# A change to a kernel

A Trainium2 kernel in raw Bass. Each change is traced through the code before it is run; then its result is given, and at the end why.

## The inputs

From the reference program:

~~~python
D_MODEL = 1024
BATCH = 1
SEQ = 512
DEPTH = 1
D_CONV = D_MODEL // 2
CONV_WIDTH = 31
M_INNER = D_MODEL // 2
M_HEADS = 4
M_HEAD_DIM = M_INNER // M_HEADS
QK_CONV_WIDTH = 4
CHUNK = 64
N_GROUPS = 4
E_PER_GROUP = 8
N_EXPERTS = N_GROUPS * E_PER_GROUP
TOP_K = 2
D_EXPERT = D_MODEL // 2
EXPERT_ROWS = 128
RMS_EPS = 1e-6
LN_EPS = 1e-5
IN_WIDTHS = (D_CONV, D_CONV, M_INNER, M_INNER, M_INNER, M_INNER, M_HEADS, M_HEADS, D_MODEL, D_MODEL)
D_IN = 2 * D_CONV + 4 * M_INNER + 2 * M_HEADS + 2 * D_MODEL
DEPTH_2 = 2
N_A_LAYERS = DEPTH_2 // 2
N_B_LAYERS = DEPTH_2 - N_A_LAYERS
A_HEADS = 8
A_DK = 128
A_DV = 128
A_CONV = 4
A_CHUNK = 64
A_QK = A_HEADS * A_DK
A_V = A_HEADS * A_DV
A_IN = 2 * A_QK + 2 * A_V + 2 * A_HEADS
B_HEADS = 16
B_KV_HEADS = 4
B_GROUP = B_HEADS // B_KV_HEADS
B_DH = 64
B_WINDOW = 128
B_BLOCK = 128
FFN_DIM = 2816
FFN_CONV = 3
EPS = 1e-6
_drawn_inputs = setup_inputs
def setup_inputs(seed=0):
    out = dict(first_inputs(seed))
    for name, value in second_inputs(seed + 1).items():
        if name != "x":
            out[name + "_2"] = value
    return out
def setup_inputs(seed=0):
    import zlib
    import numpy as np
    out = dict(_drawn_inputs(seed))
    spreads = {}
    factors = {'g_norm1': 6.671,
     'conv_dw_b': 5.256,
     'conv_ln_g': 8.0,
     'conv_ln_b': 6.669,
     'qk_conv_b': 7.338,
     'm_norm_g': 8.0,
     'g_norm2': 3.239,
     'b_rg': 8.0,
     'b_re': 8.0,
     'kv_norm_2': 3.631,
     'kv_b_2': 3.668,
     'b_norm_2': 6.147,
     'b_b_q_2': 8.0,
     'b_b_o_2': 9.834,
     'f_conv_b_2': 2.992,
     'b_sinks_2': 7.7}
    for name, (base, spread) in spreads.items():
        noise = np.random.default_rng([zlib.crc32(name.encode()), seed]).standard_normal(out[name].shape)
        drawn = base * np.exp(spread * noise) if base else spread * noise
        out[name] = __import__('jax').numpy.asarray(drawn.astype(out[name].dtype))
    for name, factor in factors.items():
        out[name] = (out[name] * factor).astype(out[name].dtype)
    return out
~~~

## The kernel

This version passes the check below. Parts that the changes do not touch are left out, as marked.

~~~python
from contextlib import ExitStack
import numpy as np
import concourse.bass as bass
from concourse import mybir
ALU = mybir.AluOpType
ACT = mybir.ActivationFunctionType
AX = mybir.AxisListType.X
F32 = mybir.dt.float32
F32R = mybir.dt.float32r
I32 = mybir.dt.int32
P = 128
D = 1024
T = 512
KD = D // P
NT = T // P
# ... lines 16 to 19 left out
QTAPS = 4
MH = 4
E = 32
NG = 4
# ... lines 24 to 32 stand in the diff
AH = 16
HD = 64
KVH = 4
FF = 2816
# ... lines 37 to 45 left out
    NVEC += _w
ROWS = [("b_router", NG + E), ("a_gate", 2 * DH), ("kv_b_v", 256), ("sinks", AH)]
ROFF, NROW = {}, 0
for _n, _w in ROWS:
# ... lines 50 to 56 stand in the diff
    NCST += _w
UNITS1 = [f"in{i}" for i in range(10)] + ["conv_out", "m_out", "w_out0", "w_out1"]
UNITS2 = ([f"a_in{i}" for i in range(8)] + ["a_out0", "a_out1"] + [f"up0_{i}" for i in range(FU)]
          + [f"down0_{i}" for i in range(6)] + ["kv", "w_q0", "w_q1", "w_o0", "w_o1"]
# ... lines 61 to 63 left out
UIDX = {n: i for i, n in enumerate(UNITS)}
# ... lines 65 to 100 left out
def build(nc, xt_in, wada, wall, wexp, w_if, w_router, w_ab, vecs, rows, b_if, cst_in, ints, att_bias, out_t):
# ... lines 102 to 105 left out
    with ctx:
# ... lines 107 to 109 left out
        def S(name):
            if name not in sems:
                sems[name] = ctx.enter_context(nc.semaphore(name))
            return sems[name]
        PS = ctx.enter_context(nc.psum_tensor("PS", [P, 8, 512], F32))
# ... lines 115 to 127 left out
        A = sb("A", [P, 59, 512])
# ... lines 129 to 140 left out
        def C(name):
            w = dict(CONSTS)[name]
            return cst[:, COFF[name]:COFF[name] + w]
# ... lines 144 to 146 left out
        ident, ones = C("ident"), C("ones")
# ... lines 148 to 152 left out
        both = sb("both", [P, NG + E])
# ... lines 154 to 157 left out
        blki = sb("blki", [1, 2 * PAIRS_ALL + 1], I32)
        used_r = [0]
        def carve(*dims):
            n = int(np.prod(dims))
            v = A[:, 48:59, :].rearrange("p a b -> p (a b)")[:, used_r[0]:used_r[0] + n]
            used_r[0] += n
            if len(dims) == 2:
                return v.rearrange("p (a b) -> p a b", b=dims[1])
            if len(dims) == 3:
                return v.rearrange("p (a b c) -> p a b c", b=dims[1], c=dims[2])
            return v
        lg = carve(NT, NG + E)
        rs = [carve(NT) for _ in range(14)]
        r4 = [carve(NT, NG) for _ in range(3)]
# ... lines 172 to 178 stand in the diff
        posi = sb("posi", [P, 2, NT], I32)
        rstdT = sb("rstdT", [P, NT])
        wab = sb("wab", [P, KD, 2 * DH])
# ... lines 182 to 212 left out
        o_sum, o_std = [sb(f"o_{n}", [P, NT, DH]) for n in ("sum", "std")]
        l_sum = [A[:, u, :] for u in (24, 25, 26, 27, 28, 29, 54, 55, 56, 57, 58)] + [rstd[:]] + [A[:, u, :] for u in (24, 25, 26, 27)]
        g_last = ab[:, :, 0:DH]
# ... lines 216 to 226 stand in the diff
                if first <= u and u + n <= first + size:
                    return v[:, u - first:u - first + n, :]
        PRODUCTS = 5
        def m_done(i, step):
            return PRODUCTS * i + (step + 1)
        def rwait(eng, sem, value):
            eng.wait_ge(sem, value)
            eng.sem_inc(S("waits"), 1)
        def doubles(eng):
            eng.wait_ge(S("blocks"), 1)
            return eng.value_load(blki[0:1, 2 * PAIRS_ALL:2 * PAIRS_ALL + 1], min_val=DOUBLES_MIN, max_val=DOUBLES_MAX)
# ... lines 238 to 288 left out
        def _(sp):
# ... lines 290 to 323 left out
            def gate_of(q, j, e):
                sp.dma_start(moe_gate[q][j], e[:, 0].rearrange("a p k n -> p (a k) n")).then_inc(S(f"wg{q}{j}"), 16)
            def up_of(j, e):
                sp.dma_start(moe_up[j], e[:, 1].rearrange("a p k n -> p (a k) n")).then_inc(S(f"wu{j}"), 16)
            def down_of(j, e):
                sp.dma_start(moe_dn[j], e[:, 2].rearrange("a p k n -> p (a k) n")).then_inc(S(f"wd{j}"), 16)
# ... lines 330 to 334 left out
            up_of(1, wexp[1:2])
            sp.wait_ge(S("mm"), UNIT_USED["w_out0"])
            gate_of(1, 0, wexp[2:3])
            sp.wait_ge(S("mm"), UNIT_USED["w_out1"])
            down_of(0, wexp[0:1])
            gate_of(1, 1, wexp[3:4])
            for t in range(NT):
                sp.wait_ge(S("ht_ev"), t + 1)
                sp.dma_start(f_tok[t * P:(t + 1) * P, :], A[:, 40 + 2 * t:42 + 2 * t, :].rearrange("p a b -> p (a b)")).then_inc(S("f_tok"), 16)
            sp.wait_ge(S("logits"), 2)
            down_of(1, wexp[1:2])
# ... lines 346 to 370 stand in the diff
                sp.dma_start(ring[:, u % 2], wall[u]).then_inc(S(f"unit{u % 2}"), 16)
            for j in range(2):
                rwait(sp, S(f"sc{j}"), 32 * n + 16 * NT)
            rwait(sp, S("m_pc"), 2 * PRODUCTS * n)
# ... lines 375 to 379 left out
            def load_up(layer):
# ... lines 381 to 383 left out
                with sp.Fori(0, (FU - 3) // 2) as i:
                    for j in range(2):
                        sp.wait_ge(S("mm"), 8 * i + UNIT_USED[UNITS[u0 + j]])
                        sp.dma_start(ring[:, (u0 + j) % 2], wall[bass.ds(2 * i + u0 + 2 + j, 1)].rearrange("a p k n -> p (a k) n")).then_inc(S(f"unit{(u0 + j) % 2}"), 16)
# ... lines 388 to 406 left out
        def _(pe):
# ... lines 408 to 603 left out
            pe.wait_ge(S("asg"), 1)
            every = asg[2].rearrange("p a b -> p (a b)")
            mm(PS[:, 7, 0:NT * E], ones, every, start=True, stop=True)
            mm(PS[:, 6, 0:NT * E], C("tri_strict"), every, start=True, stop=True).then_inc(S("rank"), 1)
            n = doubles(pe)
            pe.wait_ge(S("ht_ev"), NT)
            def rows_T(count):
                for j in range(2):
                    pe.wait_ge(S(f"xg{j}"), count)
                for k in range(KD):
# ... lines 614 to 620 stand in the diff
                    for j in range(2):
                        last = mm(PS[HALF * j:HALF * (j + 1), bank, :], x_main[:, k // 4, (k % 4) * P + HALF * j:(k % 4) * P + HALF * (j + 1)],
                                  w[j][:, k, :], start=k == 0, stop=k == KD - 1)
                last.then_inc(S("m_pc"), 1)
            rows_T(16)
            with pe.Fori(0, n) as d:
                for q in range(2):
                    for j in range(2):
                        pe.wait_ge(S(f"wg{q}{j}"), 16 * d + 16)
                    pe.wait_ge(S("m_x"), 4 * d + (2 * q + 1))
                    main_of(3, moe_gate[q])
                    for j in range(2):
                        pe.wait_ge(S(f"wu{j}"), 32 * d + 16 * (q + 1))
                    main_of(4, moe_up)
# ... lines 635 to 654 stand in the diff
                    for j in range(2):
                        pe.wait_ge(S(f"wd{j}"), 32 * d + 16 * (q + 1))
                    for half in range(2):
                        for k in range(4):
                            for j in range(2):
                                last = mm(PS[HALF * j:HALF * (j + 1), 6 + half, :], hT_main[:, k * P + HALF * j:k * P + HALF * (j + 1)],
                                          moe_dn[j][:, 4 * half + k, :], start=k == 0, stop=k == 3)
# ... lines 662 to 672 stand in the diff
                for k in range(KD):
                    last = nc.tensor.transpose(PS[:, k, t * P:(t + 1) * P], A[:, 16 + 2 * t + k // 4, (k % 4) * P:(k % 4 + 1) * P], ident)
                    if t == NT - 1:
# ... lines 676 to 776 left out
            def row_sums(c):
                heads(6 * (c % 2), lambda hd: dl[1][:, c, hd:hd + 1].broadcast_to([P, P]), lambda hd: C("tri_incl")).then_inc(S("d_gc"), 1)
# ... lines 779 to 973 left out
        def _(act):
            a_ = nc.scalar.activation
            chain = [0]
            def link(ins):
                chain[0] += 1
                ins.then_inc(S("act"), 1)
                act.wait_ge(S("act"), chain[0])
# ... lines 981 to 983 left out
            def norm(n, between=()):
# ... lines 985 to 998 left out
                inv_sqrt(token_scale if n == 3 else rstd[:], PS[:, NORM_BANK[n], :], 0, 1.0 / (QUARTER * D if n in GROUPED else D)).then_inc(S("std"), 1)
            act.wait_ge(S("small"), 32)
            act.wait_ge(S("eps"), 5)
            a_(sil_rows[:, :, 0:1], V("c", 0, KD).rearrange("p (a b) -> p a b", b=1), ACT.Silu).then_inc(S("eps"), 1)
            a_(silc[:], V("c", 0, KD), ACT.Silu).then_inc(S("eps"), 1)
            norm(0)
            def ada_rows_out(a):
                act.wait_ge(S("ada_row"), a + 1)
                a_(ada_sums(a), PS[:, ada_bank(a), :], ACT.Copy).then_inc(S("ada_ev"), 1)
            def w_hi_in(p):
                if p < PIECES_IN:
# ... lines 1010 to 1013 left out
                    a_(in_hi(p), ring[:, g % 2, :, j * P:(j + 1) * P], ACT.Copy).then_inc(S("w_hi"), 1)
            for a in range(4):
                ada_rows_out(a)
            for k in range(KD):
                act.wait_ge(S("h"), k + 1)
                a_(x_r[:, k, :], h[:, k, :], ACT.Copy).then_inc(S("h_hi"), 1)
# ... lines 1020 to 1029 left out
            for g in range(10):
                for j in range(4):
# ... lines 1032 to 1036 left out
                    a_(A[:, 4 * g + j, :], PS[:, 4 * (g % 2) + j, :], ACT.Copy if g in (0, 2, 3, 4) else ACT.Sigmoid).then_inc(S("ev_act"), 1)
                    if g == 0 and j == 0:
                        ada_rows_out(5)
                    if p == 36:
                        act.wait_ge(S("gT_mm"), 1)
                        a_(A[:, 16:20, :], PS[:, 0:4, :], ACT.Copy).then_inc(S("ev_act"), 1)
                    if p == 37:
                        for n, m in enumerate(HEAD_ORDER):
                            act.wait_ge(S("qk_cv"), n + 1)
                            a_(A[:, 44 + m, :], A[:, 44 + m, :], ACT.Silu).then_inc(S("qk"), 1)
# ... lines 1047 to 1054 left out
            def out_w_hi(q):
# ... lines 1056 to 1058 left out
                    act.wait_ge(S("mm"), out_tile(q - 4))
                a_(out_hi(q), ring[:, slot, ks, cols], ACT.Copy).then_inc(S("w_hi"), 1)
            def last_w_hi(p):
# ... lines 1062 to 1065 left out
                a_(in_hi(p), ring[:, slot, :, (p % 4) * P:(p % 4 + 1) * P], ACT.Copy).then_inc(S("w_hi"), 1)
            act.wait_ge(S("gT_ev"), 1)
            for hd in range(MH):
# ... lines 1069 to 1071 left out
                for s in range(NT):
# ... lines 1073 to 1075 left out
                    if s < NT - 1:
                        a_(A[:, 52 + s, (s + 1) * P:T], A[:, 0, (s + 1) * P:T], ACT.Exp, bias=bias).then_inc(S("ml_w"), 1)
                if hd == 0:
                    for i in range(CT):
                        act.wait_ge(S("cl_n"), i + 1)
                        a_(A[:, 40 + i, :], A[:, 40 + i, :], ACT.Silu, bias=V("conv_ln_b", i)).then_inc(S("ya_in"), 1)
# ... lines 1082 to 1085 left out
                for i in HEAD_INPUTS[hd]:
                    act.wait_ge(S("ya_in"), i + 1)
                    a_(h_r[:, i, :], A[:, 40 + i, :], ACT.Copy).then_inc(S("h_hi"), 1)
# ... lines 1089 to 1102 left out
            for hd in range(MH):
                out_w_hi(8 + hd)
                act.wait_ge(S("hm"), hd + 1)
                a_(hid_r[:, 16 + hd, :], A[:, 8 + hd, :], ACT.Copy).then_inc(S("h_hi"), 1)
            for q in range(12, 16):
                out_w_hi(q)
            for k in range(KD):
# ... lines 1110 to 1112 left out
                a_(merged_hi(k), A[:, 24 + k, :], ACT.Copy).then_inc(S("h_hi"), 1)
# ... lines 1114 to 1120 left out
            a_(lgT, PS[:, 1, :], ACT.Copy).then_inc(S("rexp"), 1)
            for t in range(NT):
                act.wait_ge(S("ht_mm"), t + 1)
                a_(A[:, 40 + 2 * t:42 + 2 * t, :], PS[:, 2 + 2 * (t % 2):4 + 2 * (t % 2), :], ACT.Copy).then_inc(S("ht_ev"), 1)
            act.wait_ge(S("rg"), 1)
            a_(r4[0], r4[0], ACT.Exp).then_inc(S("rexp"), 1)
            act.wait_ge(S("rg"), 2)
            a_(rs[8], rs[8], ACT.Exp).then_inc(S("rexp"), 1)
            n = doubles(act)
            def rows_out(count):
# ... lines 1131 to 1137 stand in the diff
                    done, turned = 2 * PRODUCTS * d, 8 * d
# ... lines 1139 to 1145 stand in the diff
                    act.wait_ge(S("m_pc"), done + m_done(q, 3))
                    rwait(act, S("sc0"), 32 * d + 16 * (q + NT))
# ... lines 1148 to 1155 stand in the diff
                act.wait_ge(S(f"unit{slot}"), 16 * (u // 2 + 1) if load_count is None else load_count)
                if free_count is not None or u > NU1:
                    act.wait_ge(S("mm"), tile_done(u - 1, j) if free_count is None else free_count)
                a_(w_hi_r[:, :, j * P:(j + 1) * P], ring[:, slot, :, j * P:(j + 1) * P], ACT.Copy).then_inc(S("w_hi"), 1)
            def h_hi(ready, count, src=None, dst=None):
                for k in range(KD):
                    act.wait_ge(S(ready), count - KD + k + 1)
                    a_((h_hi_r if dst is None else dst)[:, k, :], h[:, k, :] if src is None else A[:, src + k, :], ACT.Copy).then_inc(S("h_hi"), 1)
            def x_hi(n, gain_name, first=0, dst=h_hi_r, free=None):
                for k in range(KD):
# ... lines 1166 to 1168 left out
                    a_(dst[:, k, :], x[:, k, :], ACT.Identity, scale=V(gain_name, first + k)).then_inc(S("h_hi"), 1)
# ... lines 1170 to 1177 left out
            def sum_out(i):
# ... lines 1179 to 1181 left out
                a_(l_sum[i], PS[:, 4 * ((i // 4 + 1) % 2) + i % 4, :], ACT.Copy).then_inc(S("l_ev"), 1)
            for m in range(24):
# ... lines 1184 to 1204 left out
                a_(u, u, ACT.Silu).then_inc(S("a_silu"), 1)
# ... lines 1206 to 1217 left out
            for g in (6, 7):
                for j in range(4):
# ... lines 1220 to 1223 left out
                    a_(u, u, ACT.Silu).then_inc(S("ev_act"), 1)
# ... lines 1225 to 1235 left out
            for t in range(NT):
                b = 4 * (t % 2)
                act.wait_ge(S("vk_mm"), 2 * t + 1)
                a_(v_tok[t], heads_of(b), ACT.Copy).then_inc(S("vt"), 1)
                act.wait_ge(S("vk_mm"), 2 * t + 2)
                a_(k_tok[t], heads_of(b + 2), ACT.Copy).then_inc(S("kt"), 1)
# ... lines 1242 to 1257 left out
            a_(inv_t[32:64, :, 32:64], inv_t[32:64, :, 0:32], ACT.Copy).then_inc(S("d_la"), 1)
# ... lines 1259 to 1264 left out
            for c in range(NT):
                act.wait_ge(S("d_lm"), NT + c + 1)
                for lo in (0, 64):
                    a_(inv[c][lo:lo + 32, :, lo + 32:lo + 64], PS[lo:lo + 32, 4 + c, 0:256].rearrange("p (a b) -> p a b", b=32), ACT.Copy, scale=-1.0).then_inc(S("d_la"), 1)
            for c in range(NT):
                act.wait_ge(S("d_lm"), 4 * NT + c + 1)
                a_(kw[:, :, c * P:(c + 1) * P], heads_of(2 * (c % 2)), ACT.Copy, scale=-1.0).then_inc(S("d_la"), 1)
# ... lines 1272 to 1281 left out
            def o_hi(c):
                cols = slice(c * P, (c + 1) * P)
                act.wait_ge(S("o"), 2 * c + 2)
                a_(hid_r[:, 0:DH, cols], h[:, :, cols], ACT.Copy).then_inc(S("h_hi"), 2)
# ... lines 1286 to 1389 left out
        def _(dve):
            chain = [0]
            ts, tt, stt, cp = nc.vector.tensor_scalar, nc.vector.tensor_tensor, nc.vector.scalar_tensor_tensor, nc.vector.tensor_copy
            def link(ins):
                chain[0] += 1
                ins.then_inc(S("dve"), 1)
                dve.wait_ge(S("dve"), chain[0])
# ... lines 1397 to 1522 left out
            def out_w_lo(q):
                slot, ks, cols = out_piece(q)
                dve.wait_ge(S("w_hi"), PIECES_IN + q + 1)
                tt(ring_r[:, slot, ks, cols], ring[:, slot, ks, cols], out_hi(q).bitcast(F32), ALU.subtract).then_inc(S("w_lo"), 1)
            def last_w_lo(p):
                slot, cols = unit_slot(f"w_out{p // 4}"), slice((p % 4) * P, (p % 4 + 1) * P)
                dve.wait_ge(S("w_hi"), PIECES_IN + 16 + p + 1)
                tt(ring_r[:, slot, :, cols], ring[:, slot, :, cols], in_hi(p).bitcast(F32), ALU.subtract).then_inc(S("w_lo"), 1)
            def merged_lo(k):
                dve.wait_ge(S("h_hi"), 2 * KD + k + 1)
                tt(a_r(24 + k)[:, 0, :], A[:, 24 + k, :], merged_hi(k).bitcast(F32), ALU.subtract).then_inc(S("h_lo"), 1)
            def head_weights(hd):
                dve.wait_ge(S("ml_s"), s_scores(hd))
                for s in range(NT):
                    dve.wait_ge(S("ml_w"), 7 * hd + min(2 * s + 2, 7))
                    stt(A[:, 52 + s, s * P:T], score_place(s), float(P) ** -0.5, A[:, 52 + s, s * P:T], ALU.mult, ALU.mult).then_inc(S("ml_p"), 1)
# ... lines 1539 to 1547 left out
            for hd in range(MH):
# ... lines 1549 to 1552 left out
                for i in HEAD_INPUTS[hd]:
                    dve.wait_ge(S("h_hi"), KD + i + 1)
                    tt(h_hi_r[:, 2 + i, :], A[:, 40 + i, :], h_r[:, i, :].bitcast(F32), ALU.subtract).then_inc(S("h_lo"), 1)
# ... lines 1556 to 1558 left out
                dve.wait_ge(S("mm"), out_tile(q))
# ... lines 1560 to 1569 left out
            for hd in range(MH):
                dve.wait_ge(S("ml_mu"), hd + 1)
                stt(A[:, 8 + hd, :], PS[:, 4 + hd, :], -1.0 / P, A[:, 8 + hd, :], ALU.mult, ALU.add).then_inc(S("ml_d"), 1)
# ... lines 1573 to 1580 left out
            for hd in range(MH):
                dve.wait_ge(S("h_hi"), KD + CT + hd + 1)
                tt(hid_r[:, 8 + hd, :], A[:, 8 + hd, :], hid_r[:, 16 + hd, :].bitcast(F32), ALU.subtract).then_inc(S("h_lo"), 1)
# ... lines 1584 to 1630 left out
            tt(both[:], ident[:, 0:NG + E], ident[:, HALF:HALF + NG + E], ALU.add).then_inc(S("eps"), 1)
# ... lines 1632 to 1635 left out
            tt(r4[0], lg[:, :, 0:NG], b3(rs[0], NG), ALU.subtract).then_inc(S("rg"), 1)
# ... lines 1637 to 1647 left out
            first_of(r8[4], r8[3], rs[4], "iota8", EPG, r8[1])
            tt(rs[8], rs[4], rs[3], ALU.subtract).then_inc(S("rg"), 1)
            for c in range(2):
                link(tt(four(asg[c]), over_g(r8[2 + 2 * c]), over_e(r4[1]), ALU.mult))
            tt(asg[2], asg[0], asg[1], ALU.add).then_inc(S("asg"), 1)
            def by_expert(v):
                return v.rearrange("p (a b) -> p a b", a=1).broadcast_to([P, NT, E])
            dve.wait_ge(S("rank"), 1)
            in_tile, rank = (PS[:, b, 0:NT * E].rearrange("p (a b) -> p a b", b=E) for b in (7, 6))
            link(nc.vector.memset(asg[5][:, 0, :], 0.0))
            link(cp(asg[5][:, 1, :], in_tile[:, 0, :]))
            for t in range(1, NT):
# ... lines 1660 to 1676 stand in the diff
                link(nc.vector.tensor_reduce(rs[9 + c], asg[4], AX, ALU.add))
                cp(posi[:, c, :], rs[9 + c]).then_inc(S("posi"), 1)
            pend = er[4][0:1, :].rearrange("p (a b) -> p a b", a=1).broadcast_to([1, MORE, E])
            link(tt(blk[0:1], pend, C("iotab")[0:1, :].rearrange("p (a b) -> p a b", b=1).broadcast_to([1, MORE, E]), ALU.is_le))
# ... lines 1681 to 1687 stand in the diff
            link(nc.vector.tensor_reduce(rs[1], r4[0], AX, ALU.add))
            link(nc.vector.reciprocal(rs[2], rs[1]))
            link(ts(rs[5], rs[8], 1.0, None, ALU.add))
            link(nc.vector.reciprocal(rs[6], rs[5]))
            link(tt(wtok[:, 0, :], rs[6], rs[2], ALU.mult))
# ... lines 1693 to 1699 stand in the diff
                for q in range(2):
                    dve.wait_ge(S("m_sg"), 4 * d + (2 * q + 1))
# ... lines 1702 to 1710 stand in the diff
                cols = slice(j * P, (j + 1) * P)
                tt(ring_r[:, slot, :, cols], ring[:, slot, :, cols], w_hi_r[:, :, cols].bitcast(F32), ALU.subtract).then_inc(S("w_lo"), 1)
            for j in range(4):
                w_lo(NU1, j)
            dve.wait_ge(S("small2"), 112)
            link(cp(wab_hi, wab[:]))
            link(tt(wab_lo, wab[:], wab_hi.bitcast(F32), ALU.subtract))
            for t in range(NT):
# ... lines 1719 to 1722 left out
                stt(yy, y2[:, 0:D], wtok[:, 0, t:t + 1], yy, ALU.mult, ALU.add).then_inc(S("y_sum"), 1)
            def a_lo(k):
                dve.wait_ge(S("h_hi"), KD * (1 + MIX_SETS) + k + 1)
                stt(h_r[:, k, :], x[:, k, :], gm[:, 0, k:k + 1], h_hi_r[:, k, :].bitcast(F32), ALU.mult, ALU.subtract).then_inc(S("h_lo"), 1)
            for k in range(KD):
                dve.wait_ge(S("yT"), k + 1)
                stt(x[:, k, :], PS[:, k, :], mod[:, 40 + k:41 + k], x[:, k, :], ALU.mult, ALU.add).then_inc(S("xt"), 1)
# ... lines 1730 to 1735 left out
            def h_lo(src=None):
                for k in range(KD):
                    dve.wait_ge(S("h_hi"), KD * h_sets[0] + k + 1)
                    v, r, top = (h[:, k, :], h_r[:, k, :], h_hi_r[:, k, :]) if src is None else (A[:, src + k, :], top_r[:, k, :], hb_hi_r[:, k, :])
                    tt(r, v, top.bitcast(F32), ALU.subtract).then_inc(S("h_lo"), 1)
                h_sets[0] += 1
            def x_lo(split, ks, gain_name, first=0, dst=h_r, top=h_hi_r, free=None):
                for k in ks:
# ... lines 1744 to 1746 left out
                    stt(dst[:, k, :], x[:, k, :], V(gain_name, first + k), top[:, k, :].bitcast(F32), ALU.mult, ALU.subtract).then_inc(S("h_lo"), 1)
# ... lines 1748 to 1757 left out
            cp(ab_rows, PS[0:2 * DH, 4, :]).then_inc(S("ab_ev"), 1)
# ... lines 1759 to 1766 left out
            for m in range(24):
# ... lines 1768 to 1774 left out
                if m == 8:
# ... lines 1776 to 1781 left out
                    stt(dl[1][:], dl[1][:], -1.0, glast[:].rearrange("p (a b) -> p a b", a=1).broadcast_to([P, NT, DH]), ALU.mult, ALU.mult).then_inc(S("g"), 1)
# ... lines 1783 to 1789 left out
                if m in (20, 21):
                    for i in range(4 * (m - 20), 4 * (m - 20) + 4):
                        dve.wait_ge(S("l_r"), i + 1)
                        stt(A[:, i, :], A[:, i, :], float(P) ** -0.5, l_sum[i], ALU.mult, ALU.mult).then_inc(S("l_n"), 1)
# ... lines 1794 to 1811 left out
            cp(dl[2][:], PS[:, 7, 0:32].rearrange("p (a b) -> p a b", b=DH)).then_inc(S("gc"), 1)
# ... lines 1813 to 1824 left out
            for c in range(NT):
# ... lines 1826 to 1828 left out
                cp(dl[5][:, c, :], attn[c][:, :, P - 1]).then_inc(S("d_dl"), 1)
# ... lines 1830 to 1895 left out
            def ffn(layer, g_up, g_dn):
# ... lines 1897 to 1900 left out
                def unit(u, par, i):
                    done = [0]
                    def flink(ins):
                        done[0] += 1
                        ins.then_inc(S("dve_f"), 1)
                        dve.wait_ge(S("dve_f"), LINKS * u + (LINKS * FU * layer + done[0]))
                    for j in range(4):
# ... lines 1908 to 1918 left out
                        stt(t[:, 2:T], z[:, 0:T - 2], col("f_conv_w", 3 * layer * 2 * FT), t[:, 2:T], ALU.mult, ALU.add).then_inc(S("ev_dve"), 1)
# ... lines 1920 to 1925 left out
                def hidden(tiles):
                    for t in tiles:
                        dve.wait_ge(S("f_hi"), FT * layer + t + 1)
                        tt(hid_r[:, t, :], A[:, t, :], hidden_hi(t).bitcast(F32), ALU.subtract).then_inc(S("f_lo"), 1)
# ... lines 1930 to 1952 left out
            for j in range(4):
# ... lines 1954 to 1957 left out
                if j < 2:
                    link(tt(A[:, 8 + j, :], src, rstd[:], ALU.mult))
                    ts(A[:, 8 + j, :], A[:, 8 + j, :], V("kv_b", j), None, ALU.add).then_inc(S("ev_dve"), 1)
                else:
                    if j == 2:
                        dve.wait_ge(S("rT_mm"), 1)
                        cp(rstdT[:], PS[:, 3, 0:NT]).then_inc(S("rT"), 1)
                        dve.wait_ge(S("rT"), 1)
                    for t in range(2 * j - 4, 2 * j - 2):
                        part = slice(256 * (t % 2), 256 * (t % 2) + 256)
# ... lines 1968 to 1971 left out
            for m in range(2):
                for j in range(4):
# ... lines 1974 to 1977 left out
                    ts(A[:, 4 * m + j, :], A[:, 4 * m + j, :], V("b_b_q", 4 * m + j), float(HD) ** -0.5, ALU.add, ALU.mult).then_inc(S("ev_dve"), 1)
            def maxima(u):
# ... lines 1980 to 1993 left out
                ts(sm[0][:, j, :], sm[3][:, j, :], -1.0, None, ALU.mult).then_inc(S("at_m"), 1)
                tt(sm[2][:, j, :], sink, sm[3][:, j, :], ALU.subtract).then_inc(S("at_m"), 1)
# ... lines 1996 to 2001 left out
            def block_lo(b):
                cols = slice(b * P, (b + 1) * P)
                dve.wait_ge(S("h_hi"), KD * h_sets[0] + 2 * (b + 1))
                tt(h_r[:, :, cols], h[:, :, cols], h_hi_r[:, :, cols].bitcast(F32), ALU.subtract).then_inc(S("h_lo"), 2)
# ... lines 2006 to 2028 left out
        def _(pool):
# ... lines 2030 to 2032 left out
            for t in range(NT):
                for c in range(2):
                    pool.indirect_dma_start(slots, bass.IndirectOffsetOnAxis(ap=posi[:, c, t:t + 1], axis=0),
                                            tok[:, 2 * t + c, :], None).then_inc(S(f"sc{c}"), 16)
            n = doubles(pool)
# ... lines 2038 to 2044 stand in the diff
                pool.indirect_dma_start(xg[j].rearrange("p a b -> p (a b)"), None, f_tok,
                                        bass.IndirectOffsetOnAxis(ap=idx[0:rows_of[j], q, j, 0:1], axis=0), bounds_check=T - 1,
                                        oob_is_err=False).then_inc(S(f"xg{j}"), 16)
            for j in range(2):
                places(0, 0, j)
            for j in range(2):
                rwait(pool, S(f"idx{j}"), 16)
                gather(0, j)
                places(1, 1, j)
            with pool.Fori(0, n) as d:
                for q in range(2):
                    for j in range(2):
                        rwait(pool, S(f"idx{j}"), 32 * d + 16 * (q + 2))
                        rwait(pool, S("m_tr"), 8 * d + (4 * q + j + 1))
                        gather(1 - q, j)
                    for j in range(2):
                        rwait(pool, S(f"sc{j}"), 32 * d + 16 * (q + NT - 1))
                        nc.gpsimd.tensor_copy(sidx[0:rows_of[j], q, j, :], idx[0:rows_of[j], q, j, :]).then_inc(S("sidx"), 1)
                    rwait(pool, S("sidx"), 4 * d + (2 * q + 2))
                    for j in range(2):
                        places(2 * d + (q + 2), q, j)
                    for j in range(2):
                        rwait(pool, S(f"m_y{j}"), 2 * d + (q + 2))
# ... lines 2068 to 2070 left out
            for j in range(2):
                rwait(pool, S(f"xg{j}"), 32 * n + 16)
                rwait(pool, S(f"idx{j}"), 32 * n + 32)
# ... lines 2074 to 2090 left out
def pack(I):
# ... lines 2092 to 2138 left out
               f_conv_b=g["f_conv_b_2"], final_norm=g["final_norm_2"])
    vecs = np.concatenate([feat(np.ascontiguousarray(src[n])) for n, _ in VECS], 1)
    assert vecs.shape == (P, NVEC)
    rows = np.concatenate([g["b_rg"][0], g["b_re"][0], g["a_dt_bias_2"][0], g["a_A_log_2"][0], g["kv_b_2"][256:], g["b_sinks_2"][0]])
# ... lines 2143 to 2153 stand in the diff
    ints = np.concatenate([tokens, none], 1).astype(np.int32)
    dist = p + P - np.arange(2 * P)[None, :]
    slopes = 2.0 ** (-8.0 * np.arange(1, AH + 1, dtype=np.float32) / AH)
    ok = (dist >= 0) & (dist < P)
    att = np.where(ok[:, None, :], -slopes[None, :, None] * dist[:, None, :], NEG).astype(np.float32)
    xt = np.ascontiguousarray(g["x"][0].T.reshape(KD, P, T).transpose(1, 0, 2))
    return dict(xt_in=xt, wada=wada, wall=wall, wexp=we, w_if=wif, w_router=np.ascontiguousarray(wr), w_ab=np.ascontiguousarray(wab),
                vecs=vecs, rows=rows, b_if=np.ascontiguousarray(g["b_if"].reshape(8, 1)), cst_in=cst, ints=ints, att_bias=att)
# ... lines 2162 to 2171 left out
~~~

## The check

Each version is built for the chip and then run in the instruction-level simulator with its race detector on. The run must end, and the outputs must be finite and agree with the reference within bounds. A version can fail by a data race, a semaphore race, a deadlock, NaN or inf, wrong values, a read of memory that it has not written, or a refusal by the build. The simulator fills memory that was never written with NaN and refuses most reads of bytes that still belong to an earlier tile. The race detector takes semaphore waits and drains, with what follows from them, as order. Queue order serves between TensorE's matmuls and transposes, except in the row-tile case below; on another engine it does not order a compute instruction's write after an earlier compute instruction's read, whatever the distance. It also counts as data races, when nothing orders them, two engines on one PSUM bank and 32-partition quadrant, reads included; two matmuls from different row tiles of one tiling mode into one bank and quadrant; and two Pool instructions in which different Q7 cores both read or both write the same 16 partitions, the cores being counted from each operand's start partition. A wait on an engine's compute instruction covers its earlier compute instructions. Most reads of SBUF or PSUM bytes last written under another tensor's name are refused, padding included.

## Change 1, to the kernel above

~~~diff
--- before.py
+++ after.py
@@ -24,9 +24,10 @@
 EPG = 8
 HALF, QUARTER = 64, 32
 CAP = HALF + QUARTER
-PAIR_ROWS = 2 * CAP
+PAIR_ROWS = 2 * HALF + QUARTER
 PAIRS = E // 2
-MORE = 2 * T // (CAP + 1)
+FIXED = 2
+MORE = 2 * (2 * T // (CAP + 1 + HALF + 1))
 PAIRS_ALL = PAIRS + MORE
 SLOT_COLS = -(-(PAIRS_ALL + 2) * PAIR_ROWS // P)
 DH = 8
@@ -50,7 +51,7 @@
     ROFF[_n] = NROW
     NROW += _w
 CONSTS = [("ident", P), ("ones", P), ("after", P), ("tri_strict", P), ("tri_incl", P),
-          ("iota4", NG), ("iota8", EPG), ("iotab", MORE), ("iotae", E), ("slot0", E), ("slot1", E), ("slot2", E)]
+          ("iota4", NG), ("iota8", EPG), ("iotab", MORE), ("iotap", E), ("slot0", E), ("slot2", E)]
 COFF, NCST = {}, 0
 for _n, _w in CONSTS:
     COFF[_n] = NCST
@@ -172,7 +173,7 @@
         r8 = [carve(NT, EPG) for _ in range(5)]
         asg = [carve(NT, E) for _ in range(6)]
         lgT = rstd[:]
-        er = [carve(E) for _ in range(6)]
+        er = [carve(E) for _ in range(8)]
         blk = carve(MORE, E)
         blkf = carve(MORE + 1)
         assert used_r[0] <= 11 * 512
@@ -216,11 +217,11 @@
         token_scale = A[:, 23, :]
         moe_up, moe_dn = [A[:, 0:8], A[:, 32:40]], [A[:, 24:32], h[:]]
         moe_gate = [[A[:, 8:16], A[:, 16:24]], [ring[:, 0], ring[:, 1]]]
-        xg = [A[:, 40:42, :], A[0:HALF, 42:44, :]]
-        x_main, x_rest = A[:, 44:46, :], A[:, 46, :]
-        hid_main, hid_rest = A[:, 47, :], A[0:HALF, 48, :]
-        hT_main, hT_rest = A[:, 49, :], A[:, 50, 0:4 * HALF]
-        yb = [A[:, 51:53, :], A[0:HALF, 53:55, :]]
+        xg = [A[:, 40:42, :], A[0:QUARTER, 42:44, :]]
+        x_main, x_rest = A[:, 44:46, :], A[:, 46, 0:KD * QUARTER]
+        hid_main, hid_rest = A[:, 47, :], A[0:HALF, 48, 0:256]
+        hT_main, hT_rest = A[:, 49, :], A[:, 50, 0:2 * HALF]
+        yb = [A[:, 51:53, :], A[0:QUARTER, 53:55, :]]
         DOUBLES_MIN, DOUBLES_MAX = PAIRS // 2, -(-PAIRS_ALL // 2)
         def a_r(u, n=1):
             for first, size, v in ((0, FT, hid_r), (22, 8, hb_hi_r), (30, 8, w_hi_r), (38, 8, h_hi_r), (46, 13, top_r)):
@@ -346,25 +347,33 @@
             for j in range(2):
                 sp.wait_ge(S("m_pc"), m_done(0, 2))
                 up_of(j, wexp[2 + j:3 + j])
-            for j in range(2):
-                sp.wait_ge(S("m_pc"), m_done(0, 4))
-                down_of(j, wexp[2 + j:3 + j])
             n = doubles(sp)
-            def expert(i, j):
-                e = sp.value_load(blki[0:1, bass.ds(2 * i + j, 1)], min_val=0, max_val=E - 1)
-                return wexp[bass.ds(e, 1)]
+            def experts(pair):
+                return [wexp[bass.ds(sp.value_load(blki[0:1, bass.ds(2 * pair + j, 1)], min_val=0, max_val=E - 1), 1)] for j in range(2)]
+            def downs(es):
+                for j in range(2):
+                    down_of(j, es[j])
+            def gates(q, es):
+                for j in range(2):
+                    gate_of(q, j, es[j])
+            def ups(es):
+                for j in range(2):
+                    up_of(j, es[j])
             with sp.Fori(1, n) as d:
-                for q in range(2):
-                    es = [expert(2 * d + q, j) for j in range(2)]
-                    rwait(sp, S("m_pc"), 2 * PRODUCTS * d + m_done(q - 2, 2))
-                    for j in range(2):
-                        gate_of(q, j, es[j])
-                    rwait(sp, S("m_pc"), 2 * PRODUCTS * d + m_done(q - 1, 2))
-                    for j in range(2):
-                        up_of(j, es[j])
-                    rwait(sp, S("m_pc"), 2 * PRODUCTS * d + m_done(q - 1, 4))
-                    for j in range(2):
-                        down_of(j, es[j])
+                done = 2 * PRODUCTS * d
+                before, first, second = experts(2 * d - 1), experts(2 * d), experts(2 * d + 1)
+                gates(0, first)
+                rwait(sp, S("m_pc"), done + m_done(-2, 4))
+                downs(before)
+                rwait(sp, S("m_pc"), done + m_done(-1, 2))
+                ups(first)
+                gates(1, second)
+                rwait(sp, S("m_pc"), done + m_done(-1, 4))
+                downs(first)
+                rwait(sp, S("m_pc"), done + m_done(0, 2))
+                ups(second)
+            rwait(sp, S("m_y1"), 2 * n)
+            downs(experts(2 * n - 1))
             rwait(sp, S("m_sg"), 4 * n)
             sp.dma_start(wab[:], w_ab).then_inc(S("small2"), 16)
             for u in range(NU1, NU1 + 2):
@@ -614,7 +623,7 @@
                     last = nc.tensor.transpose(PS[:, k // 4, (k % 4) * P:(k % 4 + 1) * P], xg[0][:, k // 4, (k % 4) * P:(k % 4 + 1) * P], ident)
                 last.then_inc(S("m_tr"), 1)
                 for k in range(KD):
-                    last = nc.tensor.transpose(PS[:, 2, k * HALF:(k + 1) * HALF], xg[1][:, k // 4, (k % 4) * P:(k % 4 + 1) * P], ident[0:HALF, 0:HALF])
+                    last = nc.tensor.transpose(PS[:, 2, k * QUARTER:(k + 1) * QUARTER], xg[1][:, k // 4, (k % 4) * P:(k % 4 + 1) * P], ident[0:QUARTER, 0:QUARTER])
                 last.then_inc(S("m_tr"), 1)
             def main_of(bank, w):
                 for k in range(KD):
@@ -635,20 +644,19 @@
                     pe.wait_ge(S("m_x"), 4 * d + (2 * q + 2))
                     pe.wait_ge(S("m_y1"), 2 * d + (q + 1))
                     for k in range(KD):
-                        for part, w in enumerate((moe_gate[q], moe_up)):
-                            for j in range(2):
-                                r = HALF * part + QUARTER * j
-                                last = mm(PS[r:r + QUARTER, 5, :], x_rest[:, k * HALF + QUARTER * j:k * HALF + QUARTER * (j + 1)], w[j][:, k, :],
-                                          start=k == 0, stop=k == KD - 1)
+                        for t in range(4):
+                            w = (moe_gate[q], moe_up)[t // 2][0]
+                            last = mm(PS[QUARTER * t:QUARTER * (t + 1), 5, 0:256], x_rest[:, k * QUARTER:(k + 1) * QUARTER],
+                                      w[:, k, 256 * (t % 2):256 * (t % 2 + 1)], start=k == 0, stop=k == KD - 1)
                     last.then_inc(S("m_pc"), 1)
                     pe.wait_ge(S("m_h"), 4 * d + (2 * q + 1))
                     for k in range(4):
                         last = nc.tensor.transpose(PS[:, 3, k * P:(k + 1) * P], hid_main[:, k * P:(k + 1) * P], ident)
                     last.then_inc(S("m_tr"), 1)
                     rows_T(32 * d + 16 * (q + 2))
-                    pe.wait_ge(S("m_h"), 4 * d + (2 * q + 2))
-                    for k in range(4):
-                        last = nc.tensor.transpose(PS[:, 4, k * P:(k + 1) * P], A[:, 48, k * P:(k + 1) * P], ident)
+                    rwait(pe, S("m_h"), 4 * d + (2 * q + 2))
+                    for k in range(2):
+                        last = nc.tensor.transpose(PS[:, 4, k * HALF:(k + 1) * HALF], hid_rest[:, k * P:(k + 1) * P], ident[0:HALF, 0:HALF])
                     last.then_inc(S("m_tr"), 1)
                     pe.wait_ge(S("m_ht"), 2 * d + (q + 1))
                     pe.wait_ge(S("m_y0"), 2 * d + (q + 1))
@@ -662,11 +670,10 @@
                     last.then_inc(S("m_pc"), 1)
                     pe.wait_ge(S("m_hr"), 2 * d + (q + 1))
                     for k in range(4):
-                        for half in range(2):
-                            for j in range(2):
-                                r = HALF * half + QUARTER * j
-                                last = mm(PS[r:r + QUARTER, 5, :], hT_rest[:, k * HALF + QUARTER * j:k * HALF + QUARTER * (j + 1)],
-                                          moe_dn[j][:, 4 * half + k, :], start=k == 0, stop=k == 3)
+                        at = HALF * (k % 2) + QUARTER * (k // 2)
+                        for t in range(4):
+                            last = mm(PS[QUARTER * t:QUARTER * (t + 1), 5, 256:512], hT_rest[:, at:at + QUARTER],
+                                      moe_dn[0][:, 4 * (t // 2) + k, 256 * (t % 2):256 * (t % 2 + 1)], start=k == 0, stop=k == 3)
                     last.then_inc(S("m_pc"), 1)
             for t in range(NT):
                 pe.wait_ge(S("y_sum"), t + 1)
@@ -1131,7 +1138,7 @@
                 act.wait_ge(S("m_tr"), count)
                 a_(x_main, PS[:, 0:2, :], ACT.Copy).then_inc(S("m_x"), 1)
                 act.wait_ge(S("m_tr"), count + 1)
-                a_(x_rest, PS[:, 2, :], ACT.Copy).then_inc(S("m_x"), 1)
+                a_(x_rest, PS[:, 2, 0:KD * QUARTER], ACT.Copy).then_inc(S("m_x"), 1)
             rows_out(1)
             with act.Fori(0, n) as d:
                 for q in range(2):
@@ -1139,7 +1146,7 @@
                     act.wait_ge(S("m_pc"), done + m_done(q, 0))
                     a_(hid_main, PS[:, 3, :], ACT.Silu).then_inc(S("m_sg"), 1)
                     act.wait_ge(S("m_pc"), done + m_done(q, 2))
-                    a_(hid_rest, PS[0:HALF, 5, :], ACT.Silu).then_inc(S("m_sg"), 1)
+                    a_(hid_rest, PS[0:HALF, 5, 0:256], ACT.Silu).then_inc(S("m_sg"), 1)
                     act.wait_ge(S("m_tr"), turned + (4 * q + 3))
                     a_(hT_main, PS[:, 3, :], ACT.Copy).then_inc(S("m_ht"), 1)
                     rows_out(turned + (4 * q + 4))
@@ -1148,8 +1155,8 @@
                     a_(yb[0], PS[:, 6:8, :], ACT.Copy).then_inc(S("m_y0"), 1)
                     act.wait_ge(S("m_pc"), done + m_done(q, 4))
                     rwait(act, S("sc1"), 32 * d + 16 * (q + NT))
-                    for half in range(2):
-                        last = a_(yb[1][:, half, :], PS[HALF * half:HALF * (half + 1), 5, :], ACT.Copy)
+                    for t in range(4):
+                        last = a_(yb[1][:, t // 2, 256 * (t % 2):256 * (t % 2 + 1)], PS[QUARTER * t:QUARTER * (t + 1), 5, 256:512], ACT.Copy)
                     last.then_inc(S("m_y1"), 1)
             def w_hi(u, j, load_count=None, free_count=None, slot=None):
                 slot = u % 2 if slot is None else slot
@@ -1660,17 +1667,27 @@
                 link(tt(asg[5][:, t + 1, :] if t + 1 < NT else er[0], asg[5][:, t, :], in_tile[:, t, :], ALU.add))
             link(tt(asg[5], asg[5], rank, ALU.add))
             rank = asg[5]
-            link(ts(er[1], er[0], float(CAP), None, ALU.is_gt))
-            for rows_in in range(CAP + PAIR_ROWS, T, PAIR_ROWS):
-                link(stt(er[1], er[0], float(rows_in), er[1], ALU.is_gt, ALU.add))
+            place = er[2].rearrange("p (a b) -> p a b", b=2)
+            count = er[0].rearrange("p (a b) -> p a b", b=2)
+            link(tt(place[:, :, 0], count[:, :, 1], count[:, :, 0], ALU.is_gt))
+            link(nc.vector.memset(place[:, 0:FIXED, 0], 0.0))
+            link(ts(place[:, :, 1], place[:, :, 0], -1.0, 1.0, ALU.mult, ALU.add))
+            link(ts(er[6], er[2], -float(QUARTER), float(CAP), ALU.mult, ALU.add))
+            link(tt(er[7], er[0], er[6], ALU.subtract))
+            link(ts(er[1], er[7], 0.0, None, ALU.is_gt))
+            for rows_in in range(PAIR_ROWS, T - HALF, PAIR_ROWS):
+                link(stt(er[1], er[7], float(rows_in), er[1], ALU.is_gt, ALU.add))
             link(nc.vector.memset(er[3], 1.0))
             link(nc.vector.tensor_tensor_scan(er[4], er[3], er[1], 0.0, ALU.mult, ALU.add))
             link(tt(er[5], er[4], er[1], ALU.subtract))
             link(stt(er[5], er[5], float(PAIR_ROWS), C("slot2"), ALU.mult, ALU.add))
-            link(tt(asg[3], rank, by_expert(C("slot0")), ALU.add))
-            link(stt(asg[4], rank, float(HALF), by_expert(C("slot1")), ALU.is_ge, ALU.mult))
+            link(stt(er[5], er[2], -float(QUARTER), er[5], ALU.mult, ALU.add))
+            link(stt(er[3], er[2], float(HALF), C("slot0"), ALU.mult, ALU.add))
+            link(tt(asg[3], rank, by_expert(er[3]), ALU.add))
+            link(ts(asg[4], rank, float(HALF), float(HALF), ALU.is_ge, ALU.mult))
             link(tt(asg[3], asg[3], asg[4], ALU.add))
-            link(stt(asg[4], rank, float(CAP), by_expert(er[5]), ALU.is_ge, ALU.mult))
+            link(tt(asg[4], rank, by_expert(er[6]), ALU.is_ge))
+            link(tt(asg[4], asg[4], by_expert(er[5]), ALU.mult))
             link(tt(asg[3], asg[3], asg[4], ALU.add))
             for c in range(2):
                 link(tt(asg[4], asg[3], asg[c], ALU.mult))
@@ -1681,7 +1698,7 @@
             link(nc.vector.tensor_reduce(blkf[0:1, 0:MORE], blk[0:1], AX, ALU.add))
             link(ts(blkf[0:1, 0:MORE], blkf[0:1, 0:MORE], float(E - 1), None, ALU.min))
             link(ts(blkf[0:1, MORE:MORE + 1], er[4][0:1, E - 1:E], 0.5, DOUBLES_MIN + 0.25, ALU.mult, ALU.add))
-            link(cp(blki[0:1, 0:E], C("iotae")[0:1, :]))
+            link(tt(blki[0:1, 0:E], C("iotap")[0:1, :], er[2][0:1, :], ALU.add))
             link(cp(blki[0:1, E:2 * PAIRS_ALL].rearrange("p (a b) -> p a b", b=2), blkf[0:1, 0:MORE].rearrange("p (a b) -> p a b", b=1).broadcast_to([1, MORE, 2])))
             cp(blki[0:1, 2 * PAIRS_ALL:2 * PAIRS_ALL + 1], blkf[0:1, MORE:MORE + 1]).then_inc(S("blocks"), 1)
             dve.wait_ge(S("rexp"), 3)
@@ -1693,7 +1710,6 @@
             link(tt(wtok[:, 1, :], wtok[:, 0, :], rs[8], ALU.mult))
             nc.vector.memset(dl[5][:], 0.0).then_inc(S("m_y0"), 1)
             nc.vector.memset(dl[4][:], 0.0).then_inc(S("m_y1"), 1)
-            nc.vector.memset(A[HALF:P, 48, :], 0.0)
             link(tt(gm[:, 0, :], V("g_final", 0, KD), V("a_norm", 0, KD), ALU.mult))
             n = doubles(dve)
             with dve.Fori(0, n) as d:
@@ -1702,9 +1718,9 @@
                     dve.wait_ge(S("m_pc"), 2 * PRODUCTS * d + m_done(q, 1))
                     tt(hid_main, hid_main, PS[:, 4, :], ALU.mult).then_inc(S("m_h"), 1)
                     dve.wait_ge(S("m_sg"), 4 * d + (2 * q + 2))
-                    tt(hid_rest, hid_rest, PS[HALF:P, 5, :], ALU.mult).then_inc(S("m_h"), 1)
+                    tt(hid_rest, hid_rest, PS[HALF:P, 5, 0:256], ALU.mult).then_inc(S("m_h"), 1)
                     dve.wait_ge(S("m_tr"), 8 * d + (4 * q + 6))
-                    cp(hT_rest.rearrange("p (a b) -> p a b", b=HALF), PS[:, 4, :].rearrange("p (a b) -> p a b", b=P)[:, :, 0:HALF]).then_inc(S("m_hr"), 1)
+                    cp(hT_rest, PS[:, 4, 0:2 * HALF]).then_inc(S("m_hr"), 1)
             def w_lo(u, j, count=None, slot=None):
                 slot = u % 2 if slot is None else slot
                 dve.wait_ge(S("w_hi"), split_count(u, j) if count is None else count)
@@ -2038,7 +2054,7 @@
             for c in range(2):
                 pool.wait_ge(S(f"sc{c}"), 16 * NT)
             pool.wait_ge(S("f_tok"), 16 * NT)
-            rows_of = (P, HALF)
+            rows_of = (P, QUARTER)
             def places(i, q, j):
                 pool.dma_start(idx[0:rows_of[j], q, j, :], slots[bass.ds(PAIR_ROWS * i + P * j, rows_of[j]), :]).then_inc(S(f"idx{j}"), 16)
             def gather(q, j):
@@ -2143,11 +2159,10 @@
     p, f = np.arange(P)[:, None], np.arange(P)[None, :]
     zero = np.zeros((P, 1), np.float32)
     e = np.arange(E)
-    slot0 = PAIR_ROWS * (e // 2) + HALF * (e % 2)
-    slot1 = P - HALF + (QUARTER - HALF) * (e % 2)
-    slot2 = PAIR_ROWS * PAIRS - CAP - slot0 - slot1
+    slot0 = PAIR_ROWS * (e // 2)
+    slot2 = PAIR_ROWS * PAIRS - CAP - HALF - slot0
     cst = np.concatenate([np.eye(P), np.ones((P, P)), np.where(f < p, NEG, 0.0), (p < f) * 1.0, (p <= f) * 1.0,
-                          zero + np.arange(NG), zero + np.arange(EPG), zero + np.arange(MORE), zero + np.arange(E), zero + slot0, zero + slot1, zero + slot2], 1).astype(np.float32)
+                          zero + np.arange(NG), zero + np.arange(EPG), zero + np.arange(MORE), zero + 2 * (e // 2), zero + slot0, zero + slot2], 1).astype(np.float32)
     t = np.arange(P)[:, None, None] + P * np.arange(NT)[None, :, None] + 0 * np.arange(2)[None, None, :]
     tokens = np.stack([t, 2 * t + np.arange(2)], -1).reshape(P, -1)
     none = np.tile(np.array([T, 2 * T], np.int64), (P, SLOT_COLS))
~~~

### Trace

1. Hunks in order.
 - Constants: `PAIR_ROWS` 192→160, `FIXED = 2`, `MORE` 10→12, `PAIRS_ALL` 26→28, `SLOT_COLS` 42→38; `CONSTS` drops `slot1` and turns `iotae` into `iotap`.
 - `er` has 8 vectors. `xg[1]` and `yb[1]` take 32 partitions; `x_rest`, `hid_rest` and `hT_rest` shrink.
 - SP: weight DMAs are reordered, and the last pair's down load moves behind `m_y1`.
 - PE: rest rows use only `w[0]`, in four column tiles of bank 5 (0:256 for gate/up, 256:512 for down); bank 2 and bank 4 transposes shrink; one `m_h` wait becomes `rwait`.
 - ACT: matching copies, four for `yb[1]`. DVE: new placement arithmetic, the A 48 memset removed, smaller reads.
 - Pool: `rows_of = (P, QUARTER)`. Host: constants.

2. Is `MORE` enough? An ordinary pair needs 97 rows for one extra block and 97+65=162 for two. A fixed pair can give one block for 65, through its second expert. Worst case over 1024 assignments: 65+65 gives 2 blocks, then 5·162=810 gives 10, leaving 84, too few for another. The total is 12, which equals `MORE`. One expert holds at most 512 rows, so its overflow is at most 448. The thresholds 0, 160 and 320 give 3 blocks, 480 rows. Sufficient.

3. Do the slots stay in range? The last extra block ends at (16+12)·160=4480. Prefetching reaches pair 2·13+3=29, so rows up to 29·160+128+32=4800; 38·128=4864 rows are laid out. The definition of `slots` is left out; the host's `none` uses `SLOT_COLS`. The double count is 12·0.5+8.25=14.25 at most, matching `DOUBLES_MAX` 14.

4. Carved space: 144+56+48+160+768+256+384+13=1829 floats, against 5632. It covers units 48 to 51, as MoE buffers do. Could ACT write `hid_rest` in unit 48 while DVE still reads `rs` or `r4`? PE's rest product waits `m_y1` for at least 1, which is incremented by the `dl[4]` memset after both linked `wtok` products. ACT's `hid_rest` write waits for that product. `blk` and `er` are last read before the same increment. Ordered.

5. Placement arithmetic. `er[2]` is 0 or 1 per expert, and complementary within a pair. Capacity `er[6]` is 96 or 64.
 - Place 0: rank 10 → base+10; rank 64 → base+128; rank 95 → base+159.
 - Place 1: rank 63 → base+64+63=base+127.
 - Overflow, place 0, rank 96: slot0+96+64+160b+2560−160−slot0 = 2560+160b.
 - Overflow, place 1, rank 64: slot0+64+64+64+160b+2400−slot0−32 = 2560+160b.
 All land correctly. `er[3]` is rewritten only after the scan that reads it, with `link` between. Each new dependent DVE instruction also has `link`, which waits on `S("dve")`; the VectorE page of the Trainium skill names a semaphore among the cures for a stale same-engine read.

6. Does the weight list invert the placement? `blki[e] = 2*(e//2) + er[2][e]`. With place (1,0), the pair reads 2p+1 then 2p, and swapping is its own inverse. The first two pairs are forced to (0,1), so hard-coded loads `wexp[0:1]` to `wexp[3:4]` agree. The float sum enters I32, like the old converting copy. The packed constants follow `CONSTS`, with widths 12, 32, 32, 32 at the end.

7. SP: `gates(0, first)` has no wait beside it. Can it overwrite weights in use? At d=1, the earlier static wait is `m_pc ≥ m_done(0,2)=3`, so pair 0's gate reads are over. At d=2, the previous trip ended on 10+3=13, so pair 2 has finished product 2. For general d it is 10d−7, exactly the old condition. Closed.

8. Other loads at d=1. Down for pair 1 waits 10−5=5, pair 0 complete. Up for pair 2 and gate for pair 3 wait 10−2=8, pair 1 through product 2. Down for pair 2 waits 10. Up for pair 3 waits 13. At d=n−1 the same formulas hold, ending with up for pair 2n−1. The last down waits `m_y1 ≥ 2n`: one memset increment plus pairs 0 to 2n−2. ACT made the last of these after `m_done(q,4)`, so the down buffers are free.

9. Can this cycle deadlock? PE on pair 1 needs gate (preloaded), up (after count 3), then down, issued once count 5 arrives from pair 0. Count 8 needs no pair 1 down; count 10 does, and it was issued. Count 13 needs pair 2's gate and up, both issued. At the end, pair 2n−2 has its down load, so `m_y1` reaches 2n. No cycle. Each `wg`, `wu`, `wd` semaphore also has one load in flight, because the preceding product already waited for the earlier load; intermediate DMA counts cannot satisfy a later wait.

10. Dynamic indices: `experts(2*d-1)` starts at entry 2, and the maximum is 2·27+1=55; the count entry is 56. Six loaded values are alive at once rather than two. The Trainium skill does not say the register limit; this remains a small risk.

11. PE rest product: K=128, M=32, N=256, on partitions 32t. Each group has its own quadrant of bank 5. The PSUM page of the Trainium skill puts `first_mm` clearing per bank and quadrant, so interleaving across t is safe. Later down groups at 256:512 clear only bits, and the gate/up columns have been consumed.

12. Layout. `hid_rest` holds features 0:256 on partitions 0–31 and 256:512 on 32–63. Two 64-row transposes place feature tiles 0,1,2,3 at columns 0,64,32,96. `at = HALF * (k % 2) + QUARTER * (k // 2)` yields 0,64,32,96. Outputs at partitions 32t match ACT's `t // 2`, `256 * (t % 2)`. Eight `xg[1]` transposes fill 256 columns, which `x_rest` reads exactly. Within each transpose group the row tile is the same.

13. Bank 5 conflict? Could down writes meet ACT's or DVE's reads of 0:256? PE waits `m_h` 4d+2q+2, raised by DVE's `hid_rest` multiply, which itself waited for ACT's `m_sg`. The next pair's rest product waits `m_y1` 2d+q+1, after all four ACT reads. Bank 4 reuse is covered by `m_hr`, waited before the down-rest product. Clean.

14. Removed memset: the old transpose read all 128 partitions of A 48; the new one reads `A[0:HALF, 48, 0:256]`, all written by ACT. `m_tr` still gains four per pair: 3, 4, 5, 6 after the initial two. Stale rows in `xg[1]` are under A's own name, written by the token copies at 40+2t. The scatter of `yb` is left out, so its row count is not judged. The added `rwait` on PE increments only `waits`, which no printed line waits on.

15. No fault found. The riskiest new access is `gates(0, first)`, closed by the previous trip's `rwait(sp, S("m_pc"), done + m_done(0, 2))` and at first by the static wait. The forecast is that it passes, with residual doubt about registers and the left-out lines.

Verdict before the run: it passes the check (chance of passing: 85 in 100).

### Result

The version passed the check. It also gave the right result on a Trainium2 chip.

## Why change 1 passed

A near version failed with a data race:

~~~text
PsumBankConflict: PSUM bank conflict (core 0): PE WRITE(PS) and the earlier Activation READ(PS) both use PSUM bank 5, partitions 0-31, and nothing orders them: the earlier instruction is Activation instruction #247 and engine PE is only synchronized with Activation instructions through #245.
Prior Instruction I-8417 : ACT Activation out=[dt.float32@A_set+27136:[[30208, 32], [1, 256]]] in=[dt.float32@PS_set+2816:[[4096, 32], [1, 256]], 0, 1, 0] func=ActivationFunctionType.Copy 
[cut]
~~~

From that version to this one:

~~~diff
--- before.py
+++ after.py
@@ -643,4 +643,5 @@
                     main_of(4, moe_up)
                     pe.wait_ge(S("m_x"), 4 * d + (2 * q + 2))
+                    pe.wait_ge(S("m_y1"), 2 * d + (q + 1))
                     for k in range(KD):
                         for t in range(4):
@@ -669,5 +670,4 @@
                     last.then_inc(S("m_pc"), 1)
                     pe.wait_ge(S("m_hr"), 2 * d + (q + 1))
-                    pe.wait_ge(S("m_y1"), 2 * d + (q + 1))
                     for k in range(4):
                         at = HALF * (k % 2) + QUARTER * (k // 2)
@@ -1141,5 +1141,4 @@
                 a_(x_rest, PS[:, 2, 0:KD * QUARTER], ACT.Copy).then_inc(S("m_x"), 1)
             rows_out(1)
-            act.wait_ge(S("m_y1"), 1)
             with act.Fori(0, n) as d:
                 for q in range(2):
~~~

The riskiest place is PSUM bank 5, which holds both rest products, as it did before the change: gate/up is now in columns 0:256 and down in 256:512, each over all four quadrants. Down for pair p ends with ACT's four copies of `PS[QUARTER * t:QUARTER * (t + 1), 5, 256:512]` into `yb[1]`, and the last raises `m_y1`. PE then writes 0:256 of the same bank for pair p+1. Different columns do not help. The Trainium skill's PSUM page makes any two engines on one bank and quadrant at once a collision, and the checker counts the same.

`pe.wait_ge(S("m_y1"), 2 * d + (q + 1))` stands before that gate/up product. The `dl[4]` memset gives one increment and each finished pair one, so count p+1 means pair p-1's four reads are over.

The near version had this wait only before the down product. Its message names a PE write and an ACT read at PS offset 2816 = 5·512 + 256, partitions 0-31, written to A offset 27136 = 53·512. That read is the t = 0 copy into `yb[1]`. The PE instruction is not named; likely it is the next pair's gate/up rest matmul, the write the moved wait left open.

Inside a pair, `rwait(pe, S("m_h"), 4 * d + (2 * q + 2))` holds the down writes until DVE's multiply and, through `m_sg`, ACT's Silu have read 0:256.

The trace in hindsight. The forecast was right. Step 13 decided it: it asked about bank 5 and closed the next pair's write with `m_y1`, the line whose later position failed in the near version. Step 4 also used that wait, to keep ACT's `hid_rest` write off the carved scratch; the near version carried `act.wait_ge(S("m_y1"), 1)` there instead. Step 15 ranked `gates(0, first)` as the riskiest access, while the run shows bank 5 to be the tighter place; the order step 7 gave for the gates does hold, at 10d−7. The pass settles step 10's doubt about six loaded values at the build. The `slots` definition (step 3) and the `yb` scatter (step 14) rested on left-out lines. Nothing printed shows whether the run's routing fills all 12 extra blocks.

To carry over. When a change puts two products into different columns of one PSUM bank, check that the wait for the other engine's last read of either half stands before the first matmul that writes the bank again, not merely before the matmul that reuses the same columns.
